# A change to a kernel

A Trainium2 kernel in Tile. Each change is traced through the code before it is run; then its result is given, and at the end why.

## The inputs

From the reference program:

~~~python
D_MODEL = 2048
BATCH = 1
SEQ = 256
DEPTH = 1
A_HEADS = 8
A_HEAD_DIM = 128
A_WIDTH = A_HEADS * A_HEAD_DIM
MOBA_BLOCK = 256
MOBA_TOPK = 3
MOBA_QBLOCK = 64
R_HEADS = 4
R_QK_DIM = 256
R_V_DIM = 512
R_QK_WIDTH = R_HEADS * R_QK_DIM
R_V_WIDTH = R_HEADS * R_V_DIM
R_CHUNK = 256
_FF_RAW = -(-8 * D_MODEL // 3)
D_FF = -(-_FF_RAW // 256) * 256
EPS = 1e-6
SEQ_ALIGN = 256
GLA_HEADS = 4
GLA_DK = 128
GLA_DV = 256
GLA_RANK = 16
GLA_TAU = 16.0
GLA_CHUNK = 64
DIFF_HEADS = 4
DIFF_DQK = 128
DIFF_DV = 2 * DIFF_DQK
Q_BLOCK = 128
D_FF_2 = 5632
CONV_W = 3
GLA_QK = GLA_HEADS * GLA_DK
GLA_V = GLA_HEADS * GLA_DV
DIFF_QK = DIFF_HEADS * 2 * DIFF_DQK
DIFF_V = DIFF_HEADS * DIFF_DV
MIX_WIDTH = GLA_V + DIFF_V
IN_SPLITS = (GLA_QK, GLA_QK, GLA_V, GLA_V, GLA_RANK, DIFF_QK, DIFF_QK, DIFF_V)
IN_COLS = sum(IN_SPLITS)
_drawn_inputs = setup_inputs
def setup_inputs(seed=0):
    out = dict(first_inputs(seed))
    for name, value in second_inputs(seed + 1).items():
        if name != "x":
            out[name + "_2"] = value
    return out
def setup_inputs(seed=0):
    import zlib
    import numpy as np
    out = dict(_drawn_inputs(seed))
    spreads = {}
    factors = {'q_norm': 8.0, 'k_norm': 8.0, 'b_alpha_2': 3.052, 'lambda_q1_2': 8.0, 'conv_b_2': 5.383}
    for name, (base, spread) in spreads.items():
        noise = np.random.default_rng([zlib.crc32(name.encode()), seed]).standard_normal(out[name].shape)
        drawn = base * np.exp(spread * noise) if base else spread * noise
        out[name] = __import__('jax').numpy.asarray(drawn.astype(out[name].dtype))
    for name, factor in factors.items():
        out[name] = (out[name] * factor).astype(out[name].dtype)
    return out
~~~

## The kernel

This version passes the check below. Parts that the changes do not touch are left out, as marked.

~~~python
import math
from collections import deque
from contextlib import ExitStack
import numpy as np
import concourse.bass as bass
import concourse.tile as tile
from concourse import bacc, mybir
from concourse.bass_utils import run_bass_kernel_spmd
F32 = mybir.dt.float32
F32R = mybir.dt.float32r
BF16 = mybir.dt.bfloat16
AF = mybir.ActivationFunctionType
ALU = mybir.AluOpType
AX = mybir.AxisListType
P = 128
S = 256
D = 2048
KT = D // P
EPS = 1e-6
FF = 5632
NG = FF // 512
PARTS = ((0, 6), (6, NG))
A_HEADS = 8
R_HEADS = 4
G_HEADS = 4
D_HEADS = 4
LEVELS = (1, 2, 4, 8, 16, 32, 64)
NEG = -1.0e30
SC128 = 128 ** -0.5
SLOTS = 15
LEAD_DMA = 6
LEAD_SPLIT = 4
RAW_BUFS = 4
PART_BUFS = 5
ACC_BUFS = 4
M_BUFS = 4
class Sched:
    def __init__(self, nc, wpool, parts, room, roomy):
        self.nc, self.wp = nc, wpool
        self.blocks, self.plan = [], []
        for b in parts:
            if not isinstance(b, tuple):
                self.blocks.append(b)
                self.plan.append(("all", len(self.blocks) - 1))
            else:
                self.blocks += b[1:]
                n = len(self.blocks)
                self.plan.append((b[0], n - 2 if b[0] == "left" else n - 1))
        self.room, self.roomy = room, roomy
        self.n_dma = self.n_split = self.pos = 0
        self.raw, self.parts = {}, {}
        self.now = 0
        self.mixed = None
        self.hold = None
        self.timed = deque()
        self.work = (deque(), deque())
        self.pre, self.post = [], []
        self.ended = deque()
    def later(self, n, fn):
        self.timed.append((self.now + n, fn))
    @staticmethod
    def cuts(block, n):
        return [slice(0, n)] if block else [slice(0, n // 2), slice(n // 2, n)]
    def load(self, upto):
        upto = self.plan[min(upto, len(self.plan) - 1)][1]
        while self.n_dma <= upto:
            src = self.blocks[self.n_dma]
            n = src.shape[1]
            raw = self.wp.tile([P, 1024], F32, name="wraw", tag="wraw", bufs=RAW_BUFS)
            for c in self.cuts(self.n_dma, n):
                self.nc.sync.dma_start(raw[:, c], src[:, c])
                if self.n_dma == 0:
                    self.between()
            self.raw[self.n_dma] = raw
            self.n_dma += 1
    def split(self, upto):
        nc = self.nc
        if self.hold is not None:
            upto = min(upto, self.hold)
        while self.n_split <= min(upto, len(self.plan) - 1):
            self.load(self.n_split)
            raw = self.source(self.n_split)
            n = raw.shape[-1]
            if self.n_split in self.roomy:
                both = self.room([P, 2, 1024], F32R, name="wparts")
                hi, lo = both[:, 0], both[:, 1]
            else:
                hi = self.wp.tile([P, 1024], F32R, name="whi", tag="whi", bufs=PART_BUFS)
                lo = self.wp.tile([P, 1024], F32R, name="wlo", tag="wlo", bufs=PART_BUFS)
            for c in self.cuts(self.n_split, n):
                nc.scalar.activation(hi[:, c], raw[:, c], AF.Copy)
                self.sums(self.n_split + 1)
                nc.vector.tensor_tensor(lo[:, c], raw[:, c], hi[:, c].bitcast(F32), op=ALU.subtract)
                if self.n_split == 0:
                    self.between()
            self.parts[self.n_split] = (hi, lo)
            self.n_split += 1
    def source(self, i):
        kind, b = self.plan[i]
        if kind == "all":
            return self.raw.pop(b)
        if kind == "left":
            return self.raw[b]
        if kind == "right":
            self.raw.pop(b - 1)
            return self.raw.pop(b)[:, 512:]
        return self.mixed[:, ("sums1", "sums2").index(kind)]
# ... lines 108 to 114 left out
        tt = self.nc.vector.tensor_tensor
# ... lines 116 to 123 left out
    def advance(self, g):
        where = next(g, None)
        if where == "pre":
            self.pre.append(g)
        elif where == "post":
            self.post.append(g)
    def take(self, n=1):
        pre, self.pre = self.pre, []
        for g in pre:
            self.advance(g)
        last = self.pos + n - 1
        self.load(last + LEAD_DMA if self.hold is None else min(last + LEAD_DMA, self.hold + RAW_BUFS))
        self.split(self.pos + (1 if n > 1 else LEAD_SPLIT - (self.pos < 16)))
        post, self.post = self.post, []
        for g in post:
            self.advance(g)
        got = [self.parts.pop(self.pos + i) for i in range(n)]
        self.pos += n
        return got
    def more(self):
        self.hold += 1
        self.split(self.hold)
        self.load(self.n_split - 1 + RAW_BUFS)
    def end(self, banks, cond, fn, *args):
        self.ended.append((banks, cond, fn, args))
    def drain(self, most=0):
        while self.ended:
            banks, cond, fn, args = self.ended[0]
            if not cond():
                if sum(e[0] for e in self.ended) <= most:
                    return
                if not self.step():
                    assert self.timed
                    self.run_timed()
                continue
            self.ended.popleft()
            g = fn(*args)
            if g is not None:
                self.advance(g)
    def run_timed(self):
        self.now += 1
        due = [f for n, f in self.timed if n <= self.now]
        self.timed = deque((n, f) for n, f in self.timed if n > self.now)
        for f in due:
            f()
    def tick(self):
        self.run_timed()
        self.step()
    def step(self):
        some = False
        for w in self.work:
            while w:
                try:
                    next(w[0])
                    some = True
                    break
                except StopIteration:
                    w.popleft()
        return some
    def flush(self):
        self.drain()
        while self.timed or self.pre or self.post:
            for g in [*self.pre, *self.post]:
                (self.pre if g in self.pre else self.post).remove(g)
                self.advance(g)
            self.run_timed()
def body(ctx, tc, A, out):
    nc = tc.nc
    cst = ctx.enter_context(tc.tile_pool(name="cst", bufs=1))
    big = ctx.enter_context(tc.tile_pool(name="big", bufs=SLOTS))
    wpool = ctx.enter_context(tc.tile_pool(name="wpool", bufs=1))
    tmp = ctx.enter_context(tc.tile_pool(name="tmp", bufs=1))
    ps = ctx.enter_context(tc.tile_pool(name="ps", bufs=1, space=bass.MemoryType.PSUM))
    ctx.enter_context(tc.manual_schedule())
    def slot(shape, dt=F32, name="slot"):
        return big.tile(shape, dt, name=name, tag="T8", bufs=SLOTS)
    def t256(name):
        return tmp.tile([P, S], F32, name=name, tag="u", bufs=6)
    def t384(name):
        return tmp.tile([P, 384], F32, name=name, tag="v", bufs=5)
    def t512(name):
        return tmp.tile([P, 512], F32, name=name, tag="w", bufs=6)
    def small(n, name, bufs=2):
        return tmp.tile([P, n], F32, name=name, tag=name, bufs=bufs)
    def mtile():
        return ps.tile([P, 512], F32, name="m", tag="m", bufs=M_BUFS)
    def acc_tile():
        return ps.tile([P, 512], F32, name="acc", tag="acc", bufs=ACC_BUFS)
    late = []
    def const(name, queue=None):
        src = A[name]
        t = cst.tile(list(src.shape), F32, name="c_" + name, tag="c_" + name)
        if queue is None:
            late.append((t, src))
        else:
            queue.dma_start(t, src)
        return t
    def copy(out, in_, scale=None):
        if scale is None:
            nc.scalar.activation(out, in_, AF.Copy)
        else:
            nc.scalar.activation(out, in_, AF.Identity, scale=scale)
    def tt(out, a, b, op):
        nc.vector.tensor_tensor(out, a, b, op=op)
    def ts(out, a, s, op):
        nc.vector.tensor_scalar(out, a, s, None, op0=op)
    def stt(out, a, s, b, op0, op1):
        nc.vector.scalar_tensor_tensor(out, a, s, b, op0=op0, op1=op1)
    def split(hi, lo, src, scale=None):
        copy(hi, src, scale)
        if scale is None:
            tt(lo, src, hi.bitcast(F32), ALU.subtract)
        else:
            stt(lo, src, scale, hi.bitcast(F32), ALU.mult, ALU.subtract)
    def halves(dst, src, scale=None):
        split(dst[:, 0], dst[:, 1], src, scale)
    def highs_lows(parts):
        highs(parts)
        lows(parts)
    def highs(parts):
        for dst, src, scale in parts:
            copy(dst[:, 0], src, scale)
    def lows(parts):
        for dst, src, scale in parts:
            stt(dst[:, 1], src, scale, dst[:, 0].bitcast(F32), ALU.mult, ALU.subtract)
    def total(out, acc):
        t = tmp.tile([P, S], F32, name="t", tag="t", bufs=2)
        copy(t, acc[:, S:])
        tt(out, acc[:, :S], t, ALU.add)
    def pairs(ap, n=2):
        return ap.rearrange("p (a b) -> p a b", a=n)
    xin = [slot([P, 8, S], name="xin") for _ in range(2)]
# ... lines 256 to 260 left out
    ones = cst.tile([P, P], F32, name="ones")
    nc.vector.memset(ones, 1.0)
    warm = cst.tile([P, 1], F32, name="warm")
    nc.scalar.activation(warm, ones[:, 0:1], AF.Square)
    neghalf = cst.tile([P, 32], F32, name="neghalf")
    nc.vector.memset(neghalf, -0.5)
    junk = cst.tile([P, 512], BF16, name="junk")
    tasks = []
    roomy = set()
    def yes():
        return True
    def chunks(nk, per):
        return [list(range(k, min(k + per, nk))) for k in range(0, nk, per)]
    def T(arr, f, rhs, evac, when=yes):
        Ts([(arr, f)], rhs, [evac], when)
    def Ts(of, rhs, evacs, when=yes):
        ks = chunks(KT, 8)
        blks = [arr[f, :, c[0] * P:(c[-1] + 1) * P] for c in ks for arr, f in of]
        tasks.append(("T", blks, (ks, rhs, evacs, when)))
    def V(arr, g, lhs, evac, cs=range(KT // 2), when=yes):
        blks = [arr[g, c].rearrange("p a b -> p (a b)") for c in cs]
        tasks.append(("V", blks, ([(2 * c, 2 * c + 1) for c in cs], lhs, evac, when)))
    def by_tile(arr, g, lhs, evac_tile, hooks, cs=range(KT // 2)):
        blks = [arr[g, c].rearrange("p a b -> p (a b)") for c in cs]
        n = sum(len(t[1]) for t in tasks)
        roomy.update(range(n + 4, n + len(blks)))
        tasks.append(("B", blks, ([(2 * c, 2 * c + 1) for c in cs], lhs, evac_tile, hooks)))
    def W(arr, order, lhs, evac, evac_tile, hooks):
        order = list(order)
        blks = [arr[h, n] for h in range(2) for n in range(len(order) // 4)]
        n = sum(len(t[1]) for t in tasks)
        roomy.update(range(n + len(order) // 4, n + len(blks)))
        tasks.append(("W", blks, (order, lhs, evac, evac_tile, hooks)))
    def pair_blocks(arr, a, b, order):
        blks = []
        for c, seven in order:
            left, right = [arr[g, c].rearrange("p a b -> p (a b)") for g in (a, b)]
            blks += [("left", left, right), ("sums1",), ("sums2",), ("right",)] if seven else [left, right]
        return blks
    def pairs_of_groups(arr, of, order, lhs, comb, gate, done, first):
        blks = [b for x, y in of for b in pair_blocks(arr, x, y, order)]
        tasks.append(("S", blks, (len(of), order, lhs, comb, gate, done, first)))
    def C(fn):
        tasks.append(("C", [], fn))
    st = {}
    class Norm:
        def __init__(self, name, n, dim=D):
            self.name, self.n, self.dim = name, n, dim
            self.ready = False
            self.part = cst.tile([P, 2, n], F32, name="p_" + name)
            self.r = cst.tile([P, 2], F32, name="r_" + name)
        def feed(self, src, k, i, out=None):
            n = src.shape[-1]
            nc.scalar.activation(junk[:, :n] if out is None else out, src, AF.Square,
                                 accum_out=self.part[:, k, i:i + 1])
        def close(self, k=None):
            ms = small(2, "ms")
            if k is None:
                nc.vector.tensor_reduce(ms, self.part, axis=AX.X, op=ALU.add)
                root(self.r, ms, self.dim)
            else:
                nc.vector.tensor_reduce(ms[:, :1], self.part[:, k], axis=AX.X, op=ALU.add)
                root(self.r[:, k:k + 1], ms[:, :1], self.dim)
        def spread(self):
            m = bcast(self.r)
            self.bc = tmp.tile([P, S], F32, name="rbc", tag="rbc", bufs=1)
            copy(self.bc, m[:, :S])
            self.ready = True
    def root(out, ms, dim):
        nc.vector.tensor_scalar(ms, ms, 1.0 / dim, EPS, op0=ALU.mult, op1=ALU.add)
        nc.gpsimd.tensor_tensor(out, ms, neghalf[:, :ms.shape[-1]], op=ALU.pow)
    nx, n1, n2, nm, n3, nf = [Norm(n, c) for n, c in (("x", 1), ("x1", 4), ("x2", 4), ("m", 4), ("x3", 4), ("f", 5))]
    def bcast(col2):
        m = mtile()
        for k in range(2):
            nc.tensor.transpose(m[:, k * P:(k + 1) * P], col2[:, k:k + 1].to_broadcast([P, P]), ident)
        return m
    def new_h(key, n=4):
        st[key] = [None] * n
        st[("due", key)] = deque()
    def h_tile(key, f):
        if st[key][f // 4] is None:
            st[key][f // 4] = slot([P, 4, 2, S], F32R, name=key)
        return st[key][f // 4][:, f % 4]
    def make(key, f):
        due = st[("due", key)]
        while due and due[0][0] <= f:
            due.popleft()[1]()
    def step_of(key, f, fn, wait):
        entry = (f, fn)
        due = st[("due", key)]
        due.append(entry)
        def run():
            while any(e is entry for e in due):
                due.popleft()[1]()
        q.later(wait, run)
    def rhs_of(key, ahead=3):
        def rhs(k):
            make(key, k + ahead)
            return st[key][k // 4][:, k % 4]
        return rhs
    def turn(m, srcs, j, n=2):
        for i in range(n):
            for k, src in enumerate(srcs):
                nc.tensor.transpose(m[:, (i * len(srcs) + k) * P:][:, :P], src[:, (n * j + i) * P:][:, :P], ident)
    def turned(key, f0, srcs, use=None, then=None, gain=None, wait=2, comb=()):
        def part(j):
            def fn():
                m = mtile()
                turn(m, srcs, j)
                f = f0 + 2 * j
                if use is not None:
                    use(f, m)
                    return
                h_tile(key, f)
                dst = st[key][f // 4][:, f % 4:f % 4 + 2]
                if gain is None:
                    split(dst[:, :, 0], dst[:, :, 1], pairs(m))
                else:
                    highs_lows([(dst[:, i], m[:, cols(i, S)], gain(f + i)) for i in range(2)])
                if f // 2 in comb:
                    combine(key, comb.index(f // 2), m, [gain(f + i) for i in range(2)])
            return fn
        for j in range(2):
            step_of(key, f0 + 2 * j, part(j), wait + j)
            if then is not None:
                step_of(key, f0 + 2 * j, lambda f=f0 + 2 * j: then(f), wait + j + 1)
    def cols(g, n=512):
        return slice(g * n, (g + 1) * n)
    def combine(key, i, m, gain):
        y, s = t512("y"), t512("s4")
        for n in range(2):
            copy(y[:, cols(n, S)], m[:, cols(n, S)], gain[n])
        a11, a21, a12, a22 = [y[:, cols(n, P)] for n in range(4)]
        s1, s2, s3, s4 = [s[:, cols(n, P)] for n in range(4)]
        tt(s1, a21, a22, ALU.add)
        tt(s2, s1, a11, ALU.subtract)
        tt(s3, a11, a21, ALU.subtract)
        tt(s4, a12, s2, ALU.subtract)
        if i % 2 == 0:
            st.setdefault(("comb", key), []).append(slot([P, 2, 2, 512], F32R, name="comb"))
        halves(st[("comb", key)][i // 2][:, i % 2], s)
    def comb_of(key):
        return lambda i, n: st[("comb", key)][i // 2][:, i % 2, :, cols(n, P)]
    hx1 = rhs_of("hx1")
    def alloc(key, shape, n=None, dt=F32):
        def fn():
            st[key] = slot(shape, dt, name=key) if n is None else [slot(shape, dt, name=key) for _ in range(n)]
        C(fn)
    st["qks"] = None
    def qk_evac(key, f, base):
        def evac(acc):
            y = st[key][:, f]
            total(y, acc)
            yield "post"
            sq = tmp.tile([P, S], F32, name="sq", tag="sq", bufs=2)
            nc.scalar.activation(sq, y, AF.Square)
            def stats():
                if st["qks"] is None:
                    st["qks"] = mtile()
                for k in range(2):
                    c = base + 2 * f + k
                    nc.tensor.matmul(st["qks"][:, c:c + 1], sq[:, k * P:(k + 1) * P], ones[:, 0:1],
                                     start=True, stop=True)
            q.later(1, stats)
        return evac
    def raw_evac(key, f):
        return lambda acc: total(st[key][:, f], acc)
    def v_evac(key, g, norm):
        def evac(accs):
            for k in range(2):
                copy(st[key][:, k, cols(g)], accs[k], norm.r[:, k:k + 1])
            yield "pre"
            yield "pre"
            st[(key, g)] = True
        return evac
# ... lines 437 to 499 left out
    def transpose_rows(p):
        m = mtile()
        nc.tensor.transpose(m[:, :P], p[:, :P], ident)
        nc.tensor.transpose(m[:, P:S], p[:, P:S], ident)
        nc.tensor.transpose(m[:, S:384], p[:, S:384], ident)
        pt = t384("pt")
        copy(pt, m[:, :384])
        return pt
# ... lines 508 to 515 left out
        def evac(accs):
            if g % 2 == 0:
                st[f"vr{g // 2}"] = slot([P, 2, 2, 512], name="vr")
            dst = st[f"vr{g // 2}"][:, g % 2]
            for k in range(2):
                sm = small(1, "vsum", 4)
                nc.scalar.activation(dst[:, k], accs[k], AF.Identity, scale=nx.r[:, k:k + 1], accum_out=sm)
                mean = small(1, "vmean", 4)
                ts(mean, sm, 1.0 / 512, ALU.mult)
                ts(dst[:, k], dst[:, k], mean, ALU.subtract)
            yield "pre"
            yield "pre"
            st[("vr", g)] = True
        return evac
    zr = cst.tile([P, R_HEADS, 2], F32, name="zr")
# ... lines 531 to 572 left out
    def gr_evac(g):
        def evac(accs):
            sg = []
            for k in range(2):
                sg.append(t512("sg"))
                nc.scalar.activation(sg[k], accs[k], AF.Silu, scale=nx.r[:, k:k + 1])
            yield "pre"
            for k in range(2):
                stt(sg[k], st["z"][k][:, cols(g)], zr[:, g, k:k + 1], sg[k], ALU.mult, ALU.mult)
            turned("orr", 4 * g, sg, wait=1)
        return evac
    C(lambda: new_h("orr"))
    for g in range(4):
        V(A["w_gr"], g, hx1, gr_evac(g), when=lambda g=g: ("z", g) in st)
    def gate_evac(key, func, n):
        def evac(accs):
            st[key] = [t512("gate") for _ in range(2)]
            for k in range(2):
                nc.scalar.activation(st[key][k], accs[k], func, scale=n.r[:, k:k + 1])
        return evac
    def attn_out(accs):
        for k in range(2):
            tt(st["sa"][k], accs[k], st["sa"][k], ALU.mult)
    def ret_out(g):
        def evac(accs):
            sa, sr = st.pop("sa"), st.pop("sr")
            for k in range(2):
                tt(sr[k], accs[k], sr[k], ALU.mult)
                tt(sr[k], sr[k], sa[k], ALU.add)
            turned("mg", 4 * g, sr)
        return evac
# ... lines 604 to 609 left out
    def load_x1():
        st["x1"] = [slot([P, D], name="x1") for _ in range(2)]
        for k in range(2):
            nc.gpsimd.dma_start(st["x1"][k], A["x_rows"][k])
        new_h("hx2")
    def row_add(key, g, norm, gain, comb=()):
        def evac(accs):
            xs = [st["x1"][k][:, cols(g)] for k in range(2)]
            for k in range(2):
                tt(xs[k], accs[k], xs[k], ALU.add)
            if norm is None:
                return
            yield "pre"
            for k in range(2):
                norm.feed(xs[k], k, g)
            turned(key, 4 * g, xs, gain=lambda f: gains[gain][:, f:f + 1], wait=1, comb=comb)
            if g == 3:
                q.later(1, norm.close)
        return evac
    SEVEN = (0, 1, 2)
    ORDER = [(3, False), (0, True), (4, False), (1, True), (5, False), (2, True), (6, False), (7, False)]
    C(load_x1)
    for g in range(4):
        V(A["w_out"], g, rhs_of("mg"), row_add("hx2", g, n1, "norm_ffn", SEVEN))
    for a, b in PARTS:
        C(lambda n=b - a: new_h("act", n))
        pairs_of_groups(A["w_f1"], [(j, NG + j) for j in range(a, b)], ORDER, rhs_of("hx2"), comb_of("hx2"), n1, "act",
                        (b - a) % 2)
        if a:
            C(lambda: new_h("hx3"))
        for g in range(4):
            V(A["w_f1o"], g, lambda k, a=a: rhs_of("act")(k - 4 * a),
              row_add("hx3", g, n2 if a else None, "attn_pre_norm_2"), cs=range(2 * a, 2 * b))
    C(lambda: q.later(4, n2.spread))
    hx3 = rhs_of("hx3")
    def scaled_evac(key, f, n):
        def evac(acc):
            y = st[key][:, f]
            total(y, acc)
            tt(y, y, n.bc, ALU.mult)
        return evac
    def ga_evac(acc):
        g = t256("gaT")
        total(g, acc)
        tt(g, g, n2.bc, ALU.mult)
        nc.vector.memset(g[32:33, :], 1.0)
        st["gaT"] = g
        q.work[0].append(gla_scores())
    mk = cst.tile([P, 8, P], BF16, name="mk")
    def gla_scores():
# ... lines 660 to 678 left out
        nc.scalar.activation(e, e, AF.Exp, scale=-1.0)
# ... lines 680 to 693 left out
        for h in range(G_HEADS):
            qT, kT = st["gqk"][:, h], st["gqk"][:, 4 + h]
            hs = slice(h * P, (h + 1) * P)
            E = slot([P, 8, S], name="E")
# ... lines 698 to 747 left out
    def gqk_done():
        st["gqk_done"] = True
# ... lines 750 to 799 left out
    def rows_of(pt, v, h):
        m = mtile()
        c = slice(h * S, (h + 1) * S)
        nc.tensor.matmul(m[:, :S], pt[:, :P], v[:, 0, c], start=True, stop=True)
        nc.tensor.matmul(m[:, S:], pt[:, P:S], v[:, 0, c], start=True, stop=False)
        nc.tensor.matmul(m[:, S:], pt[:, S:], v[:, 1, c], start=False, stop=True)
        return m
    def row_stats(m, out, scale=1.0):
        ss = small(2, "ss")
        for k in range(2):
            nc.scalar.activation(junk[:, :S], m[:, cols(k, S)], AF.Square, accum_out=ss[:, k:k + 1])
        yield
        root(out, ss, 256 / scale)
# ... lines 813 to 829 left out
    def dqk_evac(h, i):
        def evac(acc):
            if h % 2 == 0 and i == 0:
                st.setdefault("dqk", []).append(slot([P, 8, S], name="dqk"))
            y = st["dqk"][h // 2][:, 4 * (h % 2) + i]
            total(y, acc)
            if i >= 2:
                tt(y, y, n2.bc, ALU.mult)
            if i == 3:
                yield "post"
                st[("dqk", h)] = True
        return evac
# ... lines 842 to 849 left out
    def gg_evac(g):
        def evac(accs):
            th = [t512("th") for _ in range(2)]
            for k in range(2):
                nc.scalar.activation(th[k], accs[k], AF.Tanh, scale=st["hr"][:, k:k + 1])
            yield "pre"
            for k in range(2):
                stt(th[k], th[k], 1.0, accs[k], ALU.add, ALU.mult)
                for i in range(2):
                    h = 2 * g + i
                    stt(th[k][:, cols(i, S)], th[k][:, cols(i, S)], zr[:, h, k:k + 1], st["og"][:, k, cols(h, S)],
                        ALU.mult, ALU.mult)
            turned("og_hl", 4 * g, th, gain=lambda f: gains["gla_norm_2"][:, f % 2:f % 2 + 1], wait=1)
        return evac
    C(lambda: new_h("og_hl", 2))
    for g in range(2):
        V(A["w_gg"], g, hx3, gg_evac(g), when=lambda g=g: ("og", 2 * g + 1) in st)
    def all_mixed():
        q.drain()
        while "ob_done" not in st:
            assert q.step() or "ob_done" in st
        st["mm"] = [slot([P, D], name="mm") for _ in range(2)]
        st["post"] = slot([P, D], name="post")
        nc.gpsimd.dma_start(st["post"], A["attn_post_norm_2"])
        new_h("hx4")
    C(all_mixed)
    og_hl = rhs_of("og_hl")
    def mixed(k):
        return og_hl(k) if k < 8 else st["ob"][k // 4 - 2][:, k % 4]
    def mix_part(acc, k, i, c):
        nm.feed(acc, k, i)
        tt(st["mm"][k][:, c], acc, st["post"][:, c], ALU.mult)
    def wo2_evac(g):
        def evac(accs):
            for k in range(2):
                mix_part(accs[k], k, g, cols(g))
        return evac
    MIX = [4, 5, 6, 7, 0, 1, 2, 3]
    for g in range(3):
        V(A["w_o_2"], g, mixed, wo2_evac(g), cs=MIX)
    def wo2_tile(k, acc):
        mix_part(acc, k, 3, cols(3))
        nm.close(k)
    def x4_row(k, g):
        x, y = [st[n][k][:, cols(g)] for n in ("x1", "mm")]
        stt(x, y, nm.r[:, k:k + 1], x, ALU.mult, ALU.add)
    def x4_feed(k, g):
        n3.feed(st["x1"][k][:, cols(g)], k, g)
    def x4_turn(k, g):
        m = mtile()
        turn(m, [st["x1"][k][:, cols(g)]], 0, 4)
        parts = [(h_tile("hx4", f)[:, :, cols(k, P)], m[:, cols(f - 4 * g, P)], gains["ffn_pre_norm_2"][:, f:f + 1])
                 for f in range(4 * g, 4 * g + 4)]
        highs(parts)
        st[("low", k, g)] = parts
    def x4_low(k, g):
        lows(st.pop(("low", k, g)))
# ... lines 907 to 911 left out
    x4_hooks = {
        (0, 0): [(x4_turn, 0, 3)], (0, 1): [(x4_low, 0, 3)], (0, 2): [(x4_row, 1, 0)],
        (0, 3): [(x4_turn, 1, 0), (x4_row, 1, 1)], (0, 4): [(x4_low, 1, 0), (x4_turn, 1, 1)],
        (0, 5): [(x4_row, 1, 2), (x4_low, 1, 1)], (0, 6): [(x4_turn, 1, 2), (x4_row, 1, 3)],
        (0, 7): [(x4_low, 1, 2), (x4_turn, 1, 3)], (1, 0): [(x4_low, 1, 3), more],
        (1, 1): [more, (x4_feed, 0, 0), (x4_feed, 0, 1)], (1, 2): [more, (x4_feed, 0, 2), (x4_feed, 0, 3)],
        (1, 3): [more, (x4_feed, 1, 0), (x4_feed, 1, 1)], (1, 4): [more, (x4_feed, 1, 2), (x4_feed, 1, 3)],
        (1, 6): [n3.close]}
    cw, cb = gains["conv_w_2"], gains["conv_b_2"]
    def scaled(name, accs, n):
        y = [t512(name) for _ in range(2)]
        for k in range(2):
            copy(y[k], accs[k], n.r[:, k:k + 1])
        return y
    def conv(f0):
        def use(f, m):
            c = t512("cv")
            st[("cv", f)] = c
            f += f0
            for i in range(2):
                nc.scalar.activation(c[:, cols(i, S)], m[:, cols(i, S)], AF.Identity,
                                     scale=cw[:, 2, f + i:f + i + 1], bias=cb[:, f + i:f + i + 1])
            for i in range(2):
                y, x = c[:, cols(i, S)], m[:, cols(i, S)]
                stt(y[:, 1:], x[:, :S - 1], cw[:, 1, f + i:f + i + 1], y[:, 1:], ALU.mult, ALU.add)
                stt(y[:, 2:], x[:, :S - 2], cw[:, 0, f + i:f + i + 1], y[:, 2:], ALU.mult, ALU.add)
        return use
    def gelu(f):
        c = st[("cv", f)]
        nc.scalar.activation(c, c, AF.Gelu_apprx_tanh)
    def gated(f, m):
        make("conv", f)
        c = st[("cv", f)]
        tt(c, m, c, ALU.mult)
    def act_split(f):
        h_tile("act", f)
        dst = st["act"][f // 4][:, f % 4:f % 4 + 2]
        split(dst[:, :, 0], dst[:, :, 1], pairs(st.pop(("cv", f))))
    def f2_evac(key, j, use, then):
        def evac(accs):
            turned(key, 4 * j, scaled("ab", accs, n3), use, then)
        return evac
    st["first"] = []
    def first_tile(k, acc):
        st["first"].append(acc)
        if k:
            q.end(2, yes, f2_evac("conv", 0, conv(0), gelu), st["first"])
    def f_out(g, part):
        def evac(accs):
            for k in range(2):
                y = st["ff"][k][:, cols(g)]
                if part == 0:
                    copy(y, accs[k])
                else:
                    out_sum(accs[k], k, g, cols(g))
            if part:
                yield "pre"
                for k in range(2):
                    out_gain(k, cols(g))
        return evac
    def out_sum(acc, k, i, c):
        y = st["ff"][k][:, c]
        tt(y, acc, y, ALU.add)
        nf.feed(y, k, i)
    def out_gain(k, c):
        y = st["ff"][k][:, c]
        tt(y, y, st["post"][:, c], ALU.mult)
    def f_last(accs):
        for k in range(2):
            out_sum(accs[k][:, :S], k, 3, cols(6, S))
        for k in range(2):
            out_gain(k, cols(6, S))
    def out_row(k, g):
        x, y = [st[n][k][:, cols(g)] for n in ("x1", "ff")]
        stt(y, y, nf.r[:, k:k + 1], x, ALU.mult, ALU.add)
        nc.sync.dma_start(out[k][:, cols(g)], y)
    def f_tile(k, acc):
        out_sum(acc[:, :S], k, 4, cols(7, S))
        nf.close(k)
        out_gain(k, cols(7, S))
        if k:
            for g in range(4):
                out_row(k, g)
    hx4 = lambda k: st["hx4"][k // 4][:, k % 4]
    def act_row(k):
        return st["act"][k // 4][:, k % 4]
    def start_ff():
        st["ff"] = [slot([P, D], name="ff") for _ in range(2)]
        st["post"] = slot([P, D], name="post")
        nc.gpsimd.dma_start(st["post"], A["ffn_post_norm_2"])
    for a, b in PARTS:
        C(lambda n=b - a: (new_h("act", n), new_h("conv", 0)))
        for j in range(a, b):
            if j:
                V(A["w_f2"], j, hx4, f2_evac("conv", j - a, conv(4 * a), gelu))
            else:
                by_tile(A["w_f2"], 0, hx4, first_tile, x4_hooks)
            V(A["w_f2"], NG + j, hx4, f2_evac("act", j - a, gated, act_split))
        if a == 0:
            C(start_ff)
        for g in range(4 if a == 0 else 3):
            V(A["w_f2o"], g, lambda k, a=a: rhs_of("act", 5)(k - 4 * a), f_out(g, a), cs=range(2 * a, 2 * b))
    W(A["w_f2os"], range(4 * PARTS[1][0], 4 * NG), lambda k: act_row(k - 4 * PARTS[1][0]), f_last, f_tile,
      {(1, g): [(out_row, 0, g)] for g in range(4)})
    blocks = [b for t in tasks for b in t[1]]
    q = Sched(nc, wpool, blocks, slot, roomy)
    new_h("hx1")
    loads = iter(range(0, 16, 2))
    hxs = iter(range(16))
    def load_xin(n=1):
        for f in [next(loads) for _ in range(n)]:
            nc.sync.dma_start(xin[f // 8][:, f % 8:f % 8 + 2], A["x"][:, f:f + 2])
    def split_x(n):
        for f in [next(hxs) for _ in range(n)]:
            halves(h_tile("hx1", f), xin[f // 8][:, f % 8], g_mix[:, f:f + 1])
    q.between = lambda: load_xin(2)
    q.load(0)
    load_xin()
# ... lines 1030 to 1053 left out
    q.work[0].append(x_stats())
    def row_products(accs, parts, ks, lhs, toks, n, first, last):
        hi, lo = parts
        for k in toks:
            for i, kk in enumerate(ks):
                x = lhs(kk)[:, :, k * P:(k + 1) * P]
                w = slice(i * n, (i + 1) * n)
                b, e = first and i == 0, last and i == len(ks) - 1
                nc.tensor.matmul(accs[k], x[:, 0], hi[:, w], start=b, stop=False)
                nc.tensor.matmul(accs[k], x[:, 0], lo[:, w], start=False, stop=False)
                nc.tensor.matmul(accs[k], x[:, 1], hi[:, w], start=False, stop=e)
    def by_tiles(ks, accs, lhs, n, evac_tile, hooks):
        kept = []
        q.hold = q.pos + len(ks)
        for t in range(2):
            for i, kk in enumerate(ks):
# ... lines 1070 to 1072 left out
                for fn in hooks.get((t, i), ()):
                    if isinstance(fn, tuple):
                        fn[0](*fn[1:])
                    else:
                        fn()
                if t == 0:
                    q.tick()
            evac_tile(t, accs[t])
        q.hold = None
    def three(acc, x, w, at, start, stop):
        hi, lo = [p[:, cols(at)] for p in w]
        nc.tensor.matmul(acc, x[:, 0], hi, start=start, stop=False)
        nc.tensor.matmul(acc, x[:, 0], lo, start=False, stop=False)
        nc.tensor.matmul(acc, x[:, 1], hi, start=False, stop=stop)
    def turn_act(key, f0, rows, tile):
        for j in range(2):
            m = tile()
            turn(m, rows, j)
            f = f0 + 2 * j
            h_tile(key, f)
            dst = st[key][f // 4][:, f % 4:f % 4 + 2]
            split(dst[:, :, 0], dst[:, :, 1], pairs(m))
    def pair_products(count, order, lhs, comb, norm, key, first):
        sevens = [i for i, (c, seven) in enumerate(order) if seven]
        prev = None
        for n in range(count):
            own, shared = (acc_tile, mtile) if (n + first) % 2 == 0 else (mtile, acc_tile)
            for i, (c, seven) in enumerate(order):
                b, e = i == 0, i == len(order) - 1
                a = [lhs(2 * c + k)[:, :, cols(t, P)] for t in range(2) for k in range(2)]
                a11, a12, a21, a22 = a
                w, = q.take()
                if seven:
                    b, e = i == sevens[0], i == sevens[-1]
                    s1, s2, s3, s4 = [comb(sevens.index(i), k) for k in range(4)]
                    if b:
                        p1, p5, p7, p6 = [shared() for _ in range(4)]
                    three(p1, a11, w, 0, b, e)
                    three(c11, a12, w, 1, False, False)
# ... lines 1112 to 1122 left out
                    if e:
                        g = [t512("g"), t512("g")]
                        u = [t512("u5"), t512("u5")]
                        copy(g[0], p1)
                        tt(u[0], p6, g[0], ALU.add)
                        tt(g[1], p7, u[0], ALU.add)
                        tt(u[0], p5, u[0], ALU.add)
                        tt(u[1], p5, g[1], ALU.add)
                else:
                    if b:
                        c11, c21 = own(), own()
                    for k in range(2):
                        three(c11, a[k], w, k, b and k == 0, e and k == 1)
                    for k in range(2):
                        three(c21, a[2 + k], w, k, b and k == 0, e and k == 1)
                    if e:
                        if prev is not None:
                            turn_act(key, 4 * (n - 1), prev, shared)
                        for k, acc in enumerate((c11, c21)):
                            tt(g[k], acc, g[k], ALU.add)
                        for k in range(2):
                            nc.scalar.activation(g[k], g[k], AF.Silu, scale=norm.r[:, k:k + 1])
                    q.tick()
                    w, = q.take()
                    if b:
                        c12, c22 = own(), own()
                    for k in range(2):
                        three(c12, a[k], w, k, b and k == 0, e and k == 1)
                    for k in range(2):
                        three(c22, a[2 + k], w, k, b and k == 0, e and k == 1)
                    if e:
                        for k, acc in enumerate((c12, c22)):
                            tt(u[k], acc, u[k], ALU.add)
                        for k in range(2):
                            stt(g[k], u[k], norm.r[:, k:k + 1], g[k], ALU.mult, ALU.mult)
                        prev = g
                q.drain(ACC_BUFS)
                q.tick()
        turned(key, 4 * (count - 1), prev)
    for kind, blks, what in tasks:
        if kind == "C":
            what()
        elif kind == "S":
            q.drain(ACC_BUFS - 2)
            pair_products(*what)
        elif kind == "T":
            ks, src, evac, when = what
            q.drain(ACC_BUFS - len(evac))
            accs = [acc_tile() for _ in evac]
            first, last = ks[0][0], ks[-1][-1]
            for chunk in ks:
                src(chunk[0])
# ... lines 1175 to 1236 left out
        start, end = blk * L, blk * L + L - 1
# ... lines 1238 to 1247 left out
def _tblk(w):
    k, f = w.shape
    return np.ascontiguousarray(w.reshape(k // P, P, f // P, P).transpose(2, 1, 0, 3).reshape(f // P, P, k))
def _vblk(w):
    k, f = w.shape
    return np.ascontiguousarray(w.reshape(k // (2 * P), 2, P, f // 512, 512).transpose(3, 0, 2, 1, 4))
def _wblk(w, order):
    k = w.shape[0] // P
    w = w[:, -512:].reshape(k, P, 2, 256)[list(order)]
    return np.ascontiguousarray(w.reshape(len(order) // 4, 4, P, 2, 256).transpose(3, 0, 2, 1, 4).reshape(2, -1, P, 1024))
def _cols(g):
    return np.ascontiguousarray(g.reshape(-1, P).T)
def _layout(a):
# ... lines 1261 to 1282 left out
    up[:16] = a["w_alpha_up_2"][0]
    up[32] = a["b_alpha_2"][0]
    r["w_alpha_up_2"] = up
    r["w_o_2"] = _vblk(a["w_o_2"][0])
    r["w_f2"] = _vblk(a["w_ffn_in_2"][0])
    r["w_f2o"] = _vblk(a["w_ffn_out_2"][0])
    r["w_f2os"] = _wblk(a["w_ffn_out_2"][0], range(4 * PARTS[1][0], 4 * NG))
    for n in ("attn_post_norm_2", "ffn_post_norm_2"):
        r[n] = np.ascontiguousarray(np.broadcast_to(a[n][0], (P, D)))
    for n in ("norm_mix", "norm_ffn", "attn_pre_norm_2", "ffn_pre_norm_2", "gla_norm_2", "diff_norm_2", "conv_b_2"):
        r[n] = _cols(a[n][0])
    r["conv_w_2"] = np.ascontiguousarray(a["conv_w_2"][0].reshape(3, FF // P, P).transpose(2, 0, 1))
    r["qk_norm"] = np.stack([a["q_norm"][0], a["k_norm"][0]], axis=1)
    r["lams"] = np.stack([a[n][0] for n in ("lambda_q1_2", "lambda_q2_2", "lambda_k1_2", "lambda_k2_2")], axis=1)
    return r
def kernel(**inputs):
    arrays = _layout({n: np.asarray(v) for n, v in inputs.items()})
    nc = bacc.Bacc("TRN2", target_bir_lowering=False, num_devices=1, dynamic_dma_scratch_size=4096)
    aps = {n: nc.dram_tensor("in_" + n, v.shape, F32, kind="ExternalInput").ap() for n, v in arrays.items()}
    out = nc.dram_tensor("out", (2, P, D), F32, kind="ExternalOutput").ap()
    with tile.TileContext(nc) as tc, ExitStack() as ctx:
        body(ctx, tc, aps, out)
    r = run_bass_kernel_spmd(nc, [{"in_" + n: v for n, v in arrays.items()}], core_ids=[0])
    got = r.results[0]["out"]
    return np.ascontiguousarray(got.reshape(1, S, D))
~~~

## The check

Each version is built for the chip and then run in the instruction-level simulator with its race detector on. The run must end, and the outputs must be finite and agree with the reference within bounds. A version can fail by a data race, a semaphore race, a deadlock, NaN or inf, wrong values, a read of memory that it has not written, or a refusal by the build. The simulator fills memory that was never written with NaN and refuses most reads of bytes that still belong to an earlier tile. Tile gives a tile its slot at its first write; tiles of one tag take their slots in the order in which the code first writes them, while other ready work may be reordered; a deadlock over slots is found when the kernel is built.

## Change 1, to the kernel above

~~~diff
--- before.py
+++ after.py
@@ -20,6 +20,7 @@
 FF = 5632
 NG = FF // 512
 PARTS = ((0, 6), (6, NG))
+PARTS_2 = ((0, 4), (4, 8), (8, NG))
 A_HEADS = 8
 R_HEADS = 4
 G_HEADS = 4
@@ -297,9 +298,9 @@
             left, right = [arr[g, c].rearrange("p a b -> p (a b)") for g in (a, b)]
             blks += [("left", left, right), ("sums1",), ("sums2",), ("right",)] if seven else [left, right]
         return blks
-    def pairs_of_groups(arr, of, order, lhs, comb, gate, done, first):
+    def pairs_of_groups(arr, of, order, lhs, comb, after, first):
         blks = [b for x, y in of for b in pair_blocks(arr, x, y, order)]
-        tasks.append(("S", blks, (len(of), order, lhs, comb, gate, done, first)))
+        tasks.append(("S", blks, (len(of), order, lhs, comb, after, first)))
     def C(fn):
         tasks.append(("C", [], fn))
     st = {}
@@ -363,10 +364,11 @@
         for i in range(n):
             for k, src in enumerate(srcs):
                 nc.tensor.transpose(m[:, (i * len(srcs) + k) * P:][:, :P], src[:, (n * j + i) * P:][:, :P], ident)
-    def turned(key, f0, srcs, use=None, then=None, gain=None, wait=2, comb=()):
+    def turned(key, f0, srcs, use=None, then=None, gain=None, wait=2, comb=(),
+               tile=mtile):
         def part(j):
             def fn():
-                m = mtile()
+                m = tile()
                 turn(m, srcs, j)
                 f = f0 + 2 * j
                 if use is not None:
@@ -388,9 +390,12 @@
     def cols(g, n=512):
         return slice(g * n, (g + 1) * n)
     def combine(key, i, m, gain):
-        y, s = t512("y"), t512("s4")
+        y = t512("y")
         for n in range(2):
             copy(y[:, cols(n, S)], m[:, cols(n, S)], gain[n])
+        sums_of(key, i, y)
+    def sums_of(key, i, y):
+        s = t512("s4")
         a11, a21, a12, a22 = [y[:, cols(n, P)] for n in range(4)]
         s1, s2, s3, s4 = [s[:, cols(n, P)] for n in range(4)]
         tt(s1, a21, a22, ALU.add)
@@ -400,6 +405,14 @@
         if i % 2 == 0:
             st.setdefault(("comb", key), []).append(slot([P, 2, 2, 512], F32R, name="comb"))
         halves(st[("comb", key)][i // 2][:, i % 2], s)
+    def combine_later(key, cs):
+        for i, c in enumerate(cs):
+            y = t512("y")
+            x = st[key][c // 2][:, 2 * c % 4:2 * c % 4 + 2].bitcast(F32)
+            tt(pairs(y), x[:, :, 0], x[:, :, 1], ALU.add)
+            yield
+            sums_of(key, i, y)
+            yield
     def comb_of(key):
         return lambda i, n: st[("comb", key)][i // 2][:, i % 2, :, cols(n, P)]
     hx1 = rhs_of("hx1")
@@ -631,10 +644,42 @@
     C(load_x1)
     for g in range(4):
         V(A["w_out"], g, rhs_of("mg"), row_add("hx2", g, n1, "norm_ffn", SEVEN))
+    def turn_act(f0, rows, tile):
+        for j in range(2):
+            m = tile()
+            turn(m, rows, j)
+            f = f0 + 2 * j
+            h_tile("act", f)
+            dst = st["act"][f // 4][:, f % 4:f % 4 + 2]
+            split(dst[:, :, 0], dst[:, :, 1], pairs(m))
+    def free_sums():
+        q.mixed = None
+    class Gated:
+        def __init__(self, count):
+            self.count = count
+        def last(self, n, shared):
+            if n:
+                turn_act(4 * (n - 1), self.rows, shared)
+        def left(self, n, accs, g, own):
+            for k in range(2):
+                tt(g[k], accs[k], g[k], ALU.add)
+            for k in range(2):
+                nc.scalar.activation(g[k], g[k], AF.Silu, scale=n1.r[:, k:k + 1])
+            self.rows = g
+        def right(self, n, accs, u, own):
+            g = self.rows
+            for k in range(2):
+                tt(u[k], accs[k], u[k], ALU.add)
+            for k in range(2):
+                stt(g[k], u[k], n1.r[:, k:k + 1], g[k], ALU.mult, ALU.mult)
+            if n == self.count - 1:
+                turned("act", 4 * n, g, tile=own)
     for a, b in PARTS:
         C(lambda n=b - a: new_h("act", n))
-        pairs_of_groups(A["w_f1"], [(j, NG + j) for j in range(a, b)], ORDER, rhs_of("hx2"), comb_of("hx2"), n1, "act",
-                        (b - a) % 2)
+        pairs_of_groups(A["w_f1"], [(j, NG + j) for j in range(a, b)], ORDER, rhs_of("hx2"), comb_of("hx2"),
+                        Gated(b - a), (b - a) % 2)
+        if a:
+            C(free_sums)
         if a:
             C(lambda: new_h("hx3"))
         for g in range(4):
@@ -947,10 +992,26 @@
         h_tile("act", f)
         dst = st["act"][f // 4][:, f % 4:f % 4 + 2]
         split(dst[:, :, 0], dst[:, :, 1], pairs(st.pop(("cv", f))))
-    def f2_evac(key, j, use, then):
+    def f2_evac(key, j, use, then, tile=mtile):
         def evac(accs):
-            turned(key, 4 * j, scaled("ab", accs, n3), use, then)
+            turned(key, 4 * j, scaled("ab", accs, n3), use, then, tile=tile)
         return evac
+    class Convolved:
+        def __init__(self, f0, j0):
+            self.f0, self.j0 = f0, j0
+        def last(self, n, shared):
+            pass
+        def rows(self, accs, y):
+            for k in range(2):
+                tt(y[k], accs[k], y[k], ALU.add)
+            for k in range(2):
+                copy(y[k], y[k], n3.r[:, k:k + 1])
+        def left(self, n, accs, g, own):
+            self.rows(accs, g)
+            turned("conv", 4 * (self.j0 + n), g, conv(self.f0), gelu, tile=own)
+        def right(self, n, accs, u, own):
+            self.rows(accs, u)
+            turned("act", 4 * (self.j0 + n), u, gated, act_split, tile=own)
     st["first"] = []
     def first_tile(k, acc):
         st["first"].append(acc)
@@ -962,9 +1023,11 @@
                 y = st["ff"][k][:, cols(g)]
                 if part == 0:
                     copy(y, accs[k])
+                elif part < PARTS_2[-1][0]:
+                    tt(y, accs[k], y, ALU.add)
                 else:
                     out_sum(accs[k], k, g, cols(g))
-            if part:
+            if part == PARTS_2[-1][0]:
                 yield "pre"
                 for k in range(2):
                     out_gain(k, cols(g))
@@ -997,21 +1060,24 @@
         return st["act"][k // 4][:, k % 4]
     def start_ff():
         st["ff"] = [slot([P, D], name="ff") for _ in range(2)]
+    def load_post():
         st["post"] = slot([P, D], name="post")
         nc.gpsimd.dma_start(st["post"], A["ffn_post_norm_2"])
-    for a, b in PARTS:
+    ORDER_2 = [(3, False), (4, False), (0, True), (5, False), (1, True), (2, True), (6, False), (7, False)]
+    end = PARTS_2[-1][0]
+    for a, b in PARTS_2:
         C(lambda n=b - a: (new_h("act", n), new_h("conv", 0)))
-        for j in range(a, b):
-            if j:
-                V(A["w_f2"], j, hx4, f2_evac("conv", j - a, conv(4 * a), gelu))
-            else:
-                by_tile(A["w_f2"], 0, hx4, first_tile, x4_hooks)
-            V(A["w_f2"], NG + j, hx4, f2_evac("act", j - a, gated, act_split))
         if a == 0:
-            C(start_ff)
-        for g in range(4 if a == 0 else 3):
+            by_tile(A["w_f2"], 0, hx4, first_tile, x4_hooks)
+            C(lambda: q.work[0].append(combine_later("hx4", SEVEN)))
+            V(A["w_f2"], NG, hx4, f2_evac("act", 0, gated, act_split, acc_tile))
+        js = range(max(a, 1), b)
+        pairs_of_groups(A["w_f2"], [(j, NG + j) for j in js], ORDER_2, hx4, comb_of("hx4"),
+                        Convolved(4 * a, js[0] - a), len(js) % 2)
+        C(start_ff if a == 0 else load_post if a == end else lambda: None)
+        for g in range(4 if a < end else 3):
             V(A["w_f2o"], g, lambda k, a=a: rhs_of("act", 5)(k - 4 * a), f_out(g, a), cs=range(2 * a, 2 * b))
-    W(A["w_f2os"], range(4 * PARTS[1][0], 4 * NG), lambda k: act_row(k - 4 * PARTS[1][0]), f_last, f_tile,
+    W(A["w_f2os"], range(4 * end, 4 * NG), lambda k: act_row(k - 4 * end), f_last, f_tile,
       {(1, g): [(out_row, 0, g)] for g in range(4)})
     blocks = [b for t in tasks for b in t[1]]
     q = Sched(nc, wpool, blocks, slot, roomy)
@@ -1084,17 +1150,8 @@
         nc.tensor.matmul(acc, x[:, 0], hi, start=start, stop=False)
         nc.tensor.matmul(acc, x[:, 0], lo, start=False, stop=False)
         nc.tensor.matmul(acc, x[:, 1], hi, start=False, stop=stop)
-    def turn_act(key, f0, rows, tile):
-        for j in range(2):
-            m = tile()
-            turn(m, rows, j)
-            f = f0 + 2 * j
-            h_tile(key, f)
-            dst = st[key][f // 4][:, f % 4:f % 4 + 2]
-            split(dst[:, :, 0], dst[:, :, 1], pairs(m))
-    def pair_products(count, order, lhs, comb, norm, key, first):
+    def pair_products(count, order, lhs, comb, after, first):
         sevens = [i for i, (c, seven) in enumerate(order) if seven]
-        prev = None
         for n in range(count):
             own, shared = (acc_tile, mtile) if (n + first) % 2 == 0 else (mtile, acc_tile)
             for i, (c, seven) in enumerate(order):
@@ -1136,12 +1193,8 @@
                     for k in range(2):
                         three(c21, a[2 + k], w, k, b and k == 0, e and k == 1)
                     if e:
-                        if prev is not None:
-                            turn_act(key, 4 * (n - 1), prev, shared)
-                        for k, acc in enumerate((c11, c21)):
-                            tt(g[k], acc, g[k], ALU.add)
-                        for k in range(2):
-                            nc.scalar.activation(g[k], g[k], AF.Silu, scale=norm.r[:, k:k + 1])
+                        after.last(n, shared)
+                        after.left(n, (c11, c21), g, own)
                     q.tick()
                     w, = q.take()
                     if b:
@@ -1151,14 +1204,9 @@
                     for k in range(2):
                         three(c22, a[2 + k], w, k, b and k == 0, e and k == 1)
                     if e:
-                        for k, acc in enumerate((c12, c22)):
-                            tt(u[k], acc, u[k], ALU.add)
-                        for k in range(2):
-                            stt(g[k], u[k], norm.r[:, k:k + 1], g[k], ALU.mult, ALU.mult)
-                        prev = g
+                        after.right(n, (c12, c22), u, own)
                 q.drain(ACC_BUFS)
                 q.tick()
-        turned(key, 4 * (count - 1), prev)
     for kind, blks, what in tasks:
         if kind == "C":
             what()
@@ -1286,7 +1334,7 @@
     r["w_o_2"] = _vblk(a["w_o_2"][0])
     r["w_f2"] = _vblk(a["w_ffn_in_2"][0])
     r["w_f2o"] = _vblk(a["w_ffn_out_2"][0])
-    r["w_f2os"] = _wblk(a["w_ffn_out_2"][0], range(4 * PARTS[1][0], 4 * NG))
+    r["w_f2os"] = _wblk(a["w_ffn_out_2"][0], range(4 * PARTS_2[-1][0], 4 * NG))
     for n in ("attn_post_norm_2", "ffn_post_norm_2"):
         r[n] = np.ascontiguousarray(np.broadcast_to(a[n][0], (P, D)))
     for n in ("norm_mix", "norm_ffn", "attn_pre_norm_2", "ffn_pre_norm_2", "gla_norm_2", "diff_norm_2", "conv_b_2"):
~~~

### Trace

1. Hunks in order.
 - `PARTS_2` is added.
 - `pairs_of_groups` takes `after` in place of `gate` and `done`.
 - `turned` gains `tile=mtile`, which picks PSUM tag m or acc.
 - `combine` is divided into itself and `sums_of`; `combine_later` is new (tag "w", T8 comb).
 - `turn_act`, `free_sums` and `Gated` move the f1 epilogue and drop `q.mixed`.
 - `f2_evac` gains `tile`; `Convolved` is new.
 - `f_out` has three cases.
 - `start_ff` is split from `load_post`.
 - `ORDER_2` and the f2 loop now use seven-product groups.
 - The W task and `w_f2os` use part (8,11).
 - `pair_products` calls `after.last/left/right`.

2. f1 epilogue. `Gated.last` turns the previous rows in `shared`, as before. `left` does add and Silu and stores `self.rows = g`; `right` multiplies. With `first = count % 2`, the last trip has (count-1+count)%2 = 1, so `own` is `mtile`, the former default of the closing `turned`. The call now comes before the last drain and tick instead of after. Its PSUM sources c12 and c22 have been read by `tt` already, so nothing is read early.

3. Who writes `q.mixed` after `free_sums`? `source` returns `self.mixed[:, ...]`. `sums` is partly left out, but `self.mixed = None` at construction, together with the passed-in `room`, shows that it starts empty and is filled later. `free_sums` runs after the second f1 pair task. The next plan entries are V blocks (4 groups of 10), further than the 4-entry split lead, so no f2 sum is in flight when the name is cleared. The allocating line itself is unseen.

4. Feature indices. Part (0,4): js = 1..3, `Convolved(0, 1)`, local f = 4*(1+n)+2j, from 4 to 14; `by_tile` and the V of `NG` give f = 0..2. Part (4,8): f0 = 16, local 0..14. Part (8,11): f0 = 32, local 0..10, so features end at 43 = FF/128-1. `conv` stores `("cv", f)` under the local f before `f += f0`, and `gated` looks up the local f. These agree.

5. Are the combinations of hx4 written before `comb("hx4")` is read? `combine_later` yields 6 times. It is queued before the V of `NG`. `ORDER_2` puts its first seven at index 2, after two plain entries with two ticks each, so 4 ticks plus whatever V gives (its loop is left out). Each tick steps `work[0]` once. V covers 8 blocks, and the previous code relied on ticks there to run `turned`. Index i matches `sevens.index(i)`: sevens at 2, 4, 5 carry c = 0, 1, 2, which is `SEVEN`. The source hi+lo is complete for features 0..5, since `x4_low` for rows 1, group 1 runs at (0,5), and `bitcast(F32)` is the form used in `split`. The timing has a small unseen part.

6. `three(c11, a12, w, 1, False, False)` inside a seven needs c11 to be started. Index 0 is plain, so c11, c21, c12, c22 are allocated and started with `b`. The stop comes at index 7, also plain. Starts and stops pair up.

7. PSUM, part 0. first = 3%2 = 1, so n=0 has own = m (4 banks), shared = acc. Could a pending m request starve? `first_tile` queues the conv turn, which the drain that closes the `by_tile` task runs, before V of `NG`, with waits of 2 and 3 ticks. The act turn of that V uses `acc_tile`; it fires within 4 ticks of S, by the end of index 1, before p1, p5, p7, p6 are allocated at index 2. `gated` also calls `make("conv", f)`, so conv cannot lag behind it.

8. PSUM between trips. Let `left` be at tick T. The mid tick makes T+1, `right` registers at T+1, index 7's closing tick is T+2. Conv parts fire at T+2 and T+3, act parts at T+3 and T+4. T+3 and T+4 are the two ticks of the next trip's index 0. They use the old own tag, which is the new shared tag, untouched until index 2. At T+2 the old c11..c22 have all been read. The new own tag was the old shared one, whose p tiles were read at the seven's end. At most 4 banks per tag are live.

9. Tag "w", 6 slots. At the seven's end g0, u0, g1, u1 are written: 4 live. cv0 at T+2 makes 5; the transposes at T+3 free g before cv1 is written, those of u follow at T+3 and T+4, and `act_split` frees cv. The next four come at index 5 of the following trip. Around V of `NG`: cv0, cv1, two "ab", plus y and s4 make 6. No seventh is needed in program order.

10. T8, 15 slots of 8 KiB. Part 0 before the next: x1 2, hx4 4, comb 2, mixed 1, act 4, ff 2 = 15. Is there one too many at part 1? Its act tiles are first written after all reads of the old act by `w_f2o` in program order, so they reuse those four. Part 2: 2+4+2+1+2+3 = 14, plus post = 15. The W roomy three come after hx4, comb and mixed have had their last reads. In part 0 the four roomy tiles and mm are dead before ff is written. It fits exactly, with no cycle.

11. Raw weights, 4 buffers, with two sevens now back to back. Load reaches pos+6 and split pos+4, so entries pos+4..pos+6 may hold raws. The worst window, right1, left2, sums1, holds left1, right1, left2, right2 = 4. The second seven's `sums1` is triggered at the split of left2, which follows the split that read sums2 of the first. Reuse of `mixed` is therefore a plain write after read, tracked by Tile.

12. Names and epilogues. `f_out`: part 0 copies, part 4 adds, part 8 calls `out_sum`, and nf gets columns 0..2, then 3 from `f_last` and 4 from `f_tile`. `load_post` fills `st["post"]` before `out_gain` at part 8; earlier parts do not read it. `n3.r` is closed at hook (1,6), before `Convolved.rows`. `w_f2os` and W both use 32..43, 3 blocks per half. `new_h` for the next part runs after `rhs_of("act", 5)` has made every act step.

13. Operand legality. `tt(y[k], accs[k], y[k])` has one PSUM input; the Trainium skill says VectorE may take at most one tensor from PSUM. `conv` reads m in the same way for either tag, and writes go to SBUF. Accuracy: the same three-product split and the same seven-product scheme as f1 uses, in float32.

14. Weighing. No fault was found in indices, PSUM, tag "w" or T8. The riskiest new access is the T8 use at exactly 15 with `mixed` held over three parts, closed by the act tiles reusing released slots in write order. The unseen residue includes `sums` and the V loop's ticks. The forecast is that the version passes.

Verdict before the run: it passes the check (chance of passing: 80 in 100).

### Result

The version produced NaN or inf.

~~~text
output 0 (1, 256, 2048): relative error nan (under 2e-2 is asked for); farthest at (0, 0, 1536): nan for 0.6803966164588928; 65536 of 524288 elements are not finite
~~~

## Trying a fix

The message gives nan, first at (0, 0, 1536), and 65536 non-finite elements. That fits 128 rows times 512 columns: token tile 0, column group 3. A NaN in `ff` would not show as one column group alone, since `nf.feed` reads every group for `nf.r`, so the likely fault is an output block never stored. `out_row(0, 3)` is reached only through the hook `(1, 3)` of `W`; `f_tile` stores all four groups for `k` = 1 only. `PARTS_2[-1]` is (8, 11), so `order` has 12 features and `len(order) // 4` is 3, where part (6, 11) gave 5. `by_tiles` looks up i = 0, 1, 2 (its `ks` is likely those chunks), and `(1, 3)` never fires. A repair has to place four rows in three hooks; the hook table alone holds the slip.

~~~diff
--- before.py
+++ after.py
@@ -1079,5 +1079,5 @@
             V(A["w_f2o"], g, lambda k, a=a: rhs_of("act", 5)(k - 4 * a), f_out(g, a), cs=range(2 * a, 2 * b))
     W(A["w_f2os"], range(4 * end, 4 * NG), lambda k: act_row(k - 4 * end), f_last, f_tile,
-      {(1, g): [(out_row, 0, g)] for g in range(4)})
+      {(1, 0): [(out_row, 0, 0)], (1, 1): [(out_row, 0, 1)], (1, 2): [(out_row, 0, 2), (out_row, 0, 3)]})
     blocks = [b for t in tasks for b in t[1]]
     q = Sched(nc, wpool, blocks, slot, roomy)
~~~

All four groups of tile 0 are now stored, the last two at hook `(1, 2)`. `f_tile(0)` has by then closed `nf` for `k` = 0 and scaled columns 7, and `f_last` must have run before it, since the other groups came out finite. No tile, slot or bank is added. The remaining risk is a wrong finite value that the nan hid, in the regrouped f2 products; their indices and sums were traced without a fault. Chance of passing: 93 in 100.

The patched version passed the check.

The failed run and the pass together show that hook `(1, 3)` was never reached and that `(1, 2)` is, so `ks` has three steps, which the try had marked as likely, the `W` branch being left out. The patch cures the fault; the patched version was not run on a chip. It gives up the one-row-per-hook spacing: two rows now share the last hook. The closing part of `f_tile` could have stored group 3 for `k` = 0 as well, so the try's sentence that a repair has to place four rows in three hooks is too strict.

## Why change 1 failed

`hooks.get((t, i), ())` returns an empty tuple for a key it lacks and says nothing of a key that is never asked for, so a store held in such a table vanishes silently. Part (6, 11) gave five steps, enough for keys 0 to 3. A chip would be harmed too: by the code no instruction stores that block, so it keeps whatever the buffer held (not run).

The trace in hindsight. Step 12 fell short. Its statement "`w_f2os` and W both use 32..43, 3 blocks per half" is true, but it held the deciding number without applying it to the hook table. The trace never mentions that table, which the diff shows as an unchanged context line.

Asking who writes each quarter of `out` for k = 0 would have exposed the gap, since `f_tile` loops over g only under `if k`.

Step 14's "No fault was found in indices" rested on that omission. The risk it named, the exact fit of 15 T8 slots, had no part in this result; the patched version keeps the same allocations.

To carry over. When a change shortens a loop, recount every table keyed by that loop's index, unchanged context lines included, above all where a `get` with a default drops unmatched keys. Then list which call writes each part of the output.
